# A change to a kernel

A Trainium2 kernel in raw Bass. Each change is traced through the code before it is run; then its result is given, and at the end why.

## The inputs

From the reference program:

~~~python
D_MODEL = 1024
BATCH = 1
SEQ = 256
DEPTH = 1
PLE_DIM = 256
GMLP_WIDTH = 1024
GMLP_GROUPS = 8
GMLP_CHUNK = 128
MOBA_HEADS = 8
MOBA_HEAD_DIM = 128
MOBA_WIDTH = MOBA_HEADS * MOBA_HEAD_DIM
MOBA_BLOCK = 256
MOBA_TOPK = 3
MOBA_QCHUNK = 32
REL_BUCKETS = 32
REL_MAX_DISTANCE = 1024
PEER_HEADS = 8
PEER_N_KEYS = 128
PEER_N_EXPERTS = PEER_N_KEYS * PEER_N_KEYS
PEER_TOPK = 16
PEER_KEY_DIM = 256
PEER_KEY_HALF = PEER_KEY_DIM // 2
PEER_TOK_CHUNK = 128
IN_WIDTHS = (GMLP_WIDTH, GMLP_WIDTH, MOBA_WIDTH, MOBA_WIDTH, MOBA_WIDTH, D_MODEL, D_MODEL)
IN_TOTAL = sum(IN_WIDTHS)
LN_EPS = 1e-5
NEG_INF = -1e30
_first_inputs = first_inputs
_narrow_inputs = first_inputs
DEPTH_2 = 2
N_MIXERS = 3
HEAD_DIM = 64
N_HEADS = D_MODEL // HEAD_DIM
D_FF = 4 * D_MODEL
ROPE_THETA = 10000.0
NORM_EPS = 1e-6
NEG_INF_2 = -1e30
NSA_KV_GROUPS = 4
NSA_CMP_LEN = 32
NSA_CMP_STRIDE = 16
NSA_CMP_HIDDEN = 4 * HEAD_DIM
NSA_SEL_LEN = 64
NSA_TOP_N = 16
NSA_WINDOW = 512
NSA_SEL_QBLOCK = 32
def setup_inputs(seed=0):
    out = dict(first_inputs(seed))
    for name, value in second_inputs(seed + 1).items():
        if name != "x":
            out[name + "_2"] = value
    for name, value in third_inputs(seed + 2).items():
        if name != "x":
            out[name + "_3"] = value
    return out
def setup_inputs(seed=0):
    import zlib
    import numpy as np
    out = dict(_drawn_inputs(seed))
    spreads = {}
    factors = {'norm_g_2': 8.0,
     'nsa_cmp_pos_2': 6.475,
     'fox_b_f_2': 3.433,
     'c_3': 3.462,
     'ada_w_3': 3.309,
     'ada_b_3': 8.0,
     'norm1_w_3': 8.0,
     'norm2_w_3': 8.0,
     'final_norm_w_3': 7.536,
     'm_w_in_3': 7.485,
     'm_i_bias_3': 24.396,
     'm_f_bias_3': 8.0,
     'm_conv_w_3': 8.0,
     'm_conv_b_3': 64.0,
     'm_norm_w_3': 8.0,
     'm_w_out_3': 7.55,
     'h_w_in_3': 6.355,
     'h_norm_w_3': 64.0,
     'h_w_out_3': 6.298,
     'ffn_w_gate_3': 6.019,
     'ffn_w_up_3': 5.619,
     'ffn_w_down_3': 5.657,
     'moe_router_3': 8.0,
     'moe_w_gate_3': 8.0,
     'moe_w_up_3': 7.524,
     'moe_w_down_3': 7.494}
    for name, (base, spread) in spreads.items():
        noise = np.random.default_rng([zlib.crc32(name.encode()), seed]).standard_normal(out[name].shape)
        drawn = base * np.exp(spread * noise) if base else spread * noise
        out[name] = jnp.asarray(drawn.astype(out[name].dtype))
    for name, factor in factors.items():
        out[name] = (out[name] * factor).astype(out[name].dtype)
    return out
~~~

## The kernel

This version passes the check below. Parts that the changes do not touch are left out, as marked.

~~~python
import math
from contextlib import ExitStack, contextmanager
import concourse.bass as bass
import numpy as np
from concourse import mybir
F32 = mybir.dt.float32
F32R = mybir.dt.float32r
BF16 = mybir.dt.bfloat16
U32 = mybir.dt.uint32
ALU = mybir.AluOpType
ACT = mybir.ActivationFunctionType
AX = mybir.AxisListType
P = 128
TOKENS = 256
# ... lines 15 to 25 left out
HEADS_A, HEADS_B, HEADS_C = 8, 16, 8
KEYS, TOPK, PEER_HEADS = 128, 16, 8
GROUPS, REP, HD = 4, 4, 64
# ... lines 29 to 32 left out
PLAIN = 3
# ... lines 34 to 43 left out
LOG_FLOOR = math.log(1e-30)
# ... lines 45 to 68 left out
    def product(w, step=WIDE):
# ... lines 70 to 185 left out
class Chain:
    def __init__(self, eng, sem):
        self.eng, self.sem, self.n = eng, sem, 0
    def __call__(self, ins):
        self.n += 1
        ins.then_inc(self.sem, 1)
        self.eng.wait_ge(self.sem, self.n)
# ... lines 193 to 233 left out
class Parts:
# ... lines 235 to 237 left out
        self.high_ready, self.split, self.block_used = high_ready, split, block_used
# ... lines 239 to 248 left out
    def high(self, act, end):
        for b in range(self.n_high, min(end, len(self.blocks))):
            if self.blocks[b][2] == 0:
                self.stream.wait(act, self.blocks[b][0])
            if b >= self.SLOTS:
                act.wait_ge(self.block_used, b - self.SLOTS + 1)
            act.activation(self.place(self.hi, b), self.raw(b), ACT.Copy).then_inc(self.high_ready, 1)
            self.n_high = b + 1
    def low(self, dve, end):
        for b in range(self.n_low, min(end, len(self.blocks))):
            dve.wait_ge(self.high_ready, b + 1)
            dve.tensor_tensor(self.place(self.lo, b), self.raw(b), self.place(self.hi, b), ALU.subtract).then_inc(self.split, 1)
            self.n_low = b + 1
# ... lines 262 to 279 left out
def build(nc, d, widths, offsets):
    ctx = ExitStack()
    with ctx:
# ... lines 283 to 286 left out
        def sbuf(name, shape, dt=F32, mem=ctx):
            return mem.enter_context(buffer(name, shape, dt))
# ... lines 289 to 291 left out
        def signals(*names):
            stage[0] += 1
            sems = [nc.alloc_semaphore(f"{n}_{stage[0]}") for n in names]
            if former:
                nc.clear_and_free_semaphores(former)
            former[:] = sems
            yield sems
        ring = sbuf("ring", [P, RING, CHUNK])
        x = sbuf("x", [P, TT, D])
        hT = sbuf("hT", [P, DK, TOKENS])
# ... lines 302 to 304 left out
        ones = sbuf("ones", [P, TOKENS])
# ... lines 306 to 354 left out
        PARTS = ("high_ready", "split", "block_used")
# ... lines 356 to 364 left out
        def parts_t(pe, weights, x_parts, at, ready, freed, x_ready=None):
# ... lines 366 to 382 left out
        def parts_n(pe, weights, x_parts, at, ready, freed, x_ready=None):
# ... lines 384 to 419 left out
        spare = sbuf("spare", [P, TT])
# ... lines 421 to 472 left out
        class PreNorm:
            SIGNALS = ("x_var_ready", "x_rstd_ready", "x_scaled", "x_turned", "x_turned_read", "x_act_hi",
# ... lines 475 to 480 left out
            def scale(self, dve):
                for t in range(TT):
                    variance(dve, x_squares, t, x_square_parts[0]).then_inc(self.var_ready, 1)
                for t in range(TT):
                    dve.wait_ge(self.rstd_ready, t + 1)
                    dve.tensor_scalar(self.xhat[:, t, :], x[:, t, :], rstd[:, t:t + 1], None, ALU.mult).then_inc(self.scaled, 1)
# ... lines 487 to 500 left out
            def split(self, dve):
                for b in range(DK):
                    dve.wait_ge(self.turned_read, b + 1)
                    if b % 2:
                        split_block(dve, hT, self.parts, b, self.part_hi, self.ready, b // 2)
                    else:
                        dve.wait_ge(self.act_hi, b // 2 + 1)
                        dve.tensor_tensor(self.parts[1][:, b, :], hT[:, b, :], self.parts[0][:, b, :],
                                          ALU.subtract).then_inc(self.ready, 1)
# ... lines 510 to 535 left out
        def mixers(mem):
            x_parts = token_parts(mem)
            uT, qT, kT = (sbuf(n, [P, DK, TOKENS], mem=mem) for n in ("uT", "qT", "kT"))
# ... lines 539 to 636 left out
            scale = float(P) ** -0.5
# ... lines 638 to 758 left out
        class HeadsT:
            SIGNALS = ("o_high_ready", "o_ready")
# ... lines 761 to 766 left out
            def high(self, act):
                for b in range(4):
                    act.activation(self.parts[0][:, 2 * b:2 * b + 2, :].rearrange("p k n -> p (k n)"), ps[:, 4 + b, :],
                                   ACT.Copy).then_inc(self.high_ready, 1)
            def low(self, dve):
                for b in range(4):
                    dve.wait_ge(self.high_ready, b + 1)
                    o = slice(2 * b, 2 * b + 2)
                    dve.tensor_tensor(self.parts[1][:, o, :].rearrange("p k n -> p (k n)"), ps[:, 4 + b, :],
                                      self.parts[0][:, o, :].rearrange("p k n -> p (k n)"), ALU.subtract).then_inc(self.ready, 2)
# ... lines 777 to 857 left out
        def feed_forward(kind, tiles, act_func, x_parts, gates=1, starts=True, stops=True, scale_by=None, work=None,
                         normalise=None, ahead=None):
# ... lines 860 to 943 left out
                    def step(j, i=None):
                        up(j + 1, i)
                        down(j, i)
# ... lines 947 to 968 left out
                    def step(j, i=None):
                        if kind == "peer" and j % GROUP == 1 and j > GROUP and (i is not None or j < tiles - KEPT + GROUP):
                            next_gates(j, i)
                        act.wait_ge(up_ready, later(j + 1, i))
                        if i is not None or j >= 2:
                            act.wait_ge(hidden_ready, later(j - 1, i))
                        act.activation(act_out[:, j % 2, :], ps[:, j % 2, 0:TOKENS], act_func).then_inc(acted, 1)
                        if i is not None or j + 2 < tiles:
                            split_up(j + 2, i)
                        if i is not None or j + 1 < tiles:
                            split_down(j + 1, i)
# ... lines 980 to 996 left out
                    def step(j, i=None):
                        b = j % 2
                        dve.wait_ge(acted, later(j + 1, i))
                        if i is not None or j >= 2:
                            dve.wait_ge(down_done, later(j - 1, i))
                        if kind == "relu2":
                            ins = dve.tensor_tensor(full[:, b, :], act_out[:, b, :], act_out[:, b, :], ALU.mult)
                        elif kind == "peer":
                            slot = j // GROUP % (KEPT // GROUP)
                            if j % GROUP == 0:
                                before = 16 * (j // KEPT + 1)
                                dve.wait_ge(gates_loaded[slot], before if i is None else i * (16 * turn // KEPT) + before)
                            blocks = lambda ap: ap.rearrange("p (b m) -> p b m", m=SPAN)
                            ins = dve.tensor_tensor(blocks(full[:, b, :]), blocks(act_out[:, b, :]), scale_by[:, slot, :, j % GROUP, :], ALU.mult)
                        elif kind == "swiglu":
                            ins = dve.tensor_tensor(full[:, b, :], act_out[:, b, :], ps[:, b, TOKENS:2 * TOKENS], ALU.mult)
                        else:
                            dve.tensor_tensor(act_out[:, b, :], act_out[:, b, :], scale_by[:, j % EXPERTS, :],
                                              ALU.mult).then_inc(scaled_ready, 1)
                            dve.wait_ge(scaled_ready, later(j + 1, i))
                            ins = dve.tensor_tensor(full[:, b, :], act_out[:, b, :], ps[:, b, TOKENS:2 * TOKENS], ALU.mult)
                        ins.then_inc(full_ready, 1)
                        dve.wait_ge(full_ready, later(j + 1, i))
                        dve.tensor_copy(hidden_hi[:, b, :], full[:, b, :]).then_inc(high_ready, 1)
                        dve.wait_ge(high_ready, later(j + 1, i))
                        dve.tensor_tensor(hidden_lo[:, b, :], full[:, b, :], hidden_hi[:, b, :], ALU.subtract).then_inc(hidden_ready, 1)
                        if i is not None or j + 2 < tiles:
                            split_up(j + 2, i)
                        if i is not None or j + 1 < tiles:
                            split_down(j + 1, i)
# ... lines 1027 to 1040 left out
        def peer(mem):
# ... lines 1042 to 1064 left out
            with ExitStack() as route:
                buf, p = params("peer", route)
                qT = sbuf("qT", [P, groups, TOKENS], mem=route)
# ... lines 1068 to 1410 left out
        def early_down(acted_of, gates, work):
            full = work[:, 1]
            first = stream.taken
            with signals("full_ready", "high_ready", "hidden_ready", "down_done", "down_hi_ready", "down_split") as (
# ... lines 1415 to 1445 left out
                def _(dve):
                    def scale(j):
                        tokens = lambda ap: ap.rearrange("p (b m) -> p b m", m=SPAN)
                        dve.tensor_tensor(tokens(full[:, j % 2, :]), tokens(acted_of(j)), gates[:, j // GROUP, :, j % GROUP, :],
                                          ALU.mult).then_inc(full_ready, 1)
# ... lines 1451 to 1564 left out
        def nsa(mem):
# ... lines 1566 to 1856 left out
            feed_forward("relu2", MLP_TILES, ACT.Relu, x_parts,
                         normalise=lambda *place: PreNorm(lambda b: col("norm_g", DK + b), x_parts, *place))
            post_norm(p["post2"])
        def fox(mem, buf_end):
            buf, p = params("fox", mem)
            x_parts = token_parts(mem)
            with ExitStack() as mix:
                qT = sbuf("qT", [P, DK, TOKENS], mem=mix)
                kT = sbuf("kT", [P, DK, TOKENS], mem=mix)
# ... lines 1866 to 1871 left out
                with signals("params_loaded", "t_ready", "t_read", "n_ready", "n_read", "act_step", "dve_step", "summed",
                             "turned", "decay_copied", "repeated", "repeated_read", "pool_step", "pick_ready", *PARTS, *PreNorm.SIGNALS) as (
                        params_loaded, t_ready, t_read, n_ready, n_read, act_step, dve_step, summed, turned, decay_copied, repeated,
                        repeated_read, pool_step, pick_ready, *sems), ExitStack() as own:
                    weights = weight_parts("t.tttnn", sems[:len(PARTS)], own)
                    norm = PreNorm(lambda b: col("norm_g", 2 * DK + b), x_parts, sems[len(PARTS):], own, xhat=v)
# ... lines 1878 to 1912 left out
                    def _(act):
                        weights.high(act, 4)
                        norm.columns(act)
                        for at in range(n_t):
                            act.wait_ge(t_ready, at + 1)
# ... lines 1918 to 1923 left out
                            act.activation(out, ps[:, at % 4, 0:TOKENS], ACT.Copy,
                                           scale=HD ** -0.5 if b < DK else 1.0).then_inc(t_read, 1)
                            weights.high(act, b + 5)
                            if at == 7:
                                act.wait_ge(act_step, 1)
                                act.activation(forget[:, 1], forget[:, 1], ACT.Exp, scale=-1.0).then_inc(act_step, 1)
                                act.wait_ge(act_step, 2)
                                act.activation(forget[:, 1], forget[:, 1], ACT.Ln, bias=1.0).then_inc(act_step, 1)
# ... lines 1932 to 1937 left out
                    def _(dve):
# ... lines 1939 to 1944 left out
                        dve.scalar_tensor_tensor(forget[:, 1], forget[:, 0], -1.0, forget[:, 0], ALU.mult, ALU.max).then_inc(act_step, 1)
                        weights.low(dve, 12)
                        dve.wait_ge(act_step, 3)
                        step(dve.scalar_tensor_tensor(forget[:, 0], forget[:, 0], 0.0, forget[:, 1], ALU.min, ALU.subtract))
                        dve.tensor_tensor_scan(forget[:, 2], ones[0:HEADS_B, :], forget[:, 0], 0.0, ALU.mult, ALU.add).then_inc(summed, 1)
# ... lines 1950 to 1988 left out
            feed_forward("relu2", MLP_TILES, ACT.Relu, x_parts,
                         normalise=lambda *place: PreNorm(lambda b: col("norm_g", 3 * DK + b), x_parts, *place))
        def add_gated(gate, mixer=None, beside=None, ahead=None):
            with signals("n_ready", "n_read", "y_gated", "x_ready", "ahead_loaded", *PARTS, *(mixer.SIGNALS if mixer else ()),
                         *(beside.SIGNALS if beside else ())) as (
                    n_ready, n_read, y_gated, x_ready, ahead_loaded, *sems), ExitStack() as own:
                x_square_parts[0] = 1 if mixer is None else 2
                if mixer is not None:
                    weights = weight_parts("nn", sems[:len(PARTS)], own)
                    mixer.begin(sems[len(PARTS):], own)
# ... lines 1999 to 2001 left out
                if beside is not None:
                    beside.begin(sems[len(PARTS):])
# ... lines 2004 to 2063 left out
        class GateRows:
            SIGNALS = ("repeated", "repeated_read")
# ... lines 2066 to 2076 left out
            def keep(self, act, t):
                for n in (2 * t, 2 * t + 1):
                    act.wait_ge(self.repeated, n + 1)
                    act.activation(self.gates[n], ps[:, 1 + n % 3, :], ACT.Copy).then_inc(self.repeated_read, 1)
        class Modulation(GateRows):
            SIGNALS = (*GateRows.SIGNALS, "turned", "shifts_kept", "raised")
# ... lines 2083 to 2094 left out
            def keep(self, act, t):
                if t == 0:
                    act.wait_ge(self.turned, 1)
                    for q in range(4):
                        last = act.activation(self.shifts[:, :, :, q],
                                              ps[:, 0, q * ADA_ROWS:(q + 1) * ADA_ROWS].rearrange("p (n m) -> p n m", n=4)[:, :, 0:4],
                                              ACT.Copy)
                    last.then_inc(self.shifts_kept, 1)
                super().keep(act, t)
            def gains(self, pool):
                o, n = offsets["cols"]["norm_w"]
                scale = self.shifts[:, :, 2:4, :].rearrange("p n a q -> p n (a q)")
                pool.wait_ge(self.shifts_kept, 1)
                pool.tensor_tensor(self.gain[:], scale, ones[:, 0:n].rearrange("p (n k) -> p n k", k=DK), ALU.add).then_inc(self.raised, 1)
                pool.wait_ge(self.raised, 1)
                pool.tensor_tensor(self.gain[:], self.gain[:], cols[:, o:o + n].rearrange("p (n k) -> p n k", k=DK), ALU.mult)
        class HeadNorm:
            SIGNALS = ("o_squared", "o_var_ready", "o_rstd_ready", "o_normed", "o_step", "o_turned", "o_high_ready", "o_ready")
# ... lines 2113 to 2122 left out
            def operands(self, dve, weights):
# ... lines 2124 to 2131 left out
                for h in range(HEADS_C + 2):
# ... lines 2133 to 2139 left out
                    if b >= 0:
                        dve.wait_ge(self.high_ready, b + 1)
                        dve.scalar_tensor_tensor(self.parts[1][:, b, :], ps[:, b % 4, 0:TOKENS], col("head_w", self.first_w + b),
                                                 self.parts[0][:, b, :], ALU.mult, ALU.subtract).then_inc(self.ready, 1)
# ... lines 2144 to 2146 left out
            def high(self, act, weights):
                for b in range(DK):
                    act.wait_ge(self.turned, b + 1)
                    act.activation(self.parts[0][:, b, :], ps[:, b % 4, 0:TOKENS], ACT.Copy,
                                   scale=col("head_w", self.first_w + b)).then_inc(self.high_ready, 1)
                    if b in (2, 4):
                        weights.high(act, b // 2 + 2)
            def power(self, pool):
                pool.wait_ge(self.var_ready, 1)
                v = self.var[:].rearrange("p t h -> p (t h)")
                pool.tensor_tensor(v, v, minus_half[:, 0:TT * HEADS_C], ALU.pow).then_inc(self.rstd_ready, 1)
# ... lines 2158 to 2165 left out
        def mlstm(mem, x_parts, normalise):
            qkT = sbuf("qkT", [P, DK, TOKENS], mem=mem)
            v = sbuf("v", [P, TT, D], mem=mem)
            out_gate = sbuf("out_gate", [P, TT, D], mem=mem)
# ... lines 2170 to 2175 left out
            with ExitStack() as conv, signals(
# ... lines 2177 to 2184 left out
                weights = weight_parts("t.tnnnn", sems[:len(PARTS)], conv)
                norm = normalise(x_parts, sems[len(PARTS):], conv, out_gate)
# ... lines 2187 to 2205 left out
                def _(pe):
# ... lines 2207 to 2228 left out
                    def scores(p):
                        for h in (2 * p, 2 * p + 1):
# ... lines 2231 to 2233 left out
                            pe.matmul(ps[:, h % 2, P:TRI], q[:, P:TOKENS], k, start=True, stop=True).then_inc(scored, 1)
# ... lines 2235 to 2262 left out
                def _(act):
# ... lines 2264 to 2266 left out
                    for at in range(DK + 2):
                        act.wait_ge(t_ready, at + 1)
                        if at in (4, 5):
                            act.activation(gate_t[:, at - 4], ps[lanes, at % 4, 0:TOKENS], ACT.Identity,
                                           bias=col("i_bias" if at == 4 else "f_bias", rows=HEADS_C)).then_inc(t_read, 1)
# ... lines 2272 to 2275 left out
                        if at == 8:
                            act.wait_ge(act_step, 1)
                            act.activation(gate_t[:, 0], gate_t[:, 0], ACT.Tanh, scale=1.0 / IGATE_CAP).then_inc(act_step, 1)
                            act.activation(gate_t[:, 2], gate_t[:, 2], ACT.Exp, scale=-1.0).then_inc(act_step, 1)
                            act.wait_ge(act_step, 3)
                            act.activation(gate_t[:, 2], gate_t[:, 2], ACT.Ln, bias=1.0).then_inc(act_step, 1)
# ... lines 2282 to 2292 left out
                    for g, heads in enumerate(halves):
                        weights.high(act, DK + 11 + 4 * g)
                        act.wait_ge(biased, g + 1)
                        act.activation(least[:, heads[0]:heads[-1] + 1, :], top[:, heads[0]:heads[-1] + 1, :], ACT.Exp)
                        for h in heads:
                            for t in range(TT):
                                o = probs[h][:, part[t]]
                                last = act.activation(o, o, ACT.Exp, bias=top[:, h, t:t + 1])
                            if h % 2 == 1:
                                last.then_inc(exped, 1)
                                weights.high(act, DK + 12 + 4 * g if h == heads[1] else 0)
                    weights.high(act, 24)
                    for p in range(n_pairs):
                        act.wait_ge(divided, p + 1)
                        for h in (2 * p, 2 * p + 1):
                            o = probs[h][:, part[1]]
                            act.activation(o, o, ACT.Copy, scale=total[:, h, 1:2]).then_inc(far_ready, 1)
# ... lines 2310 to 2314 left out
                        if p < TT:
                            act.wait_ge(n_read, 4)
                            act.activation(out_gate[:, p, :], out_gate[:, p, :], ACT.Sigmoid)
                @block.vector
                def _(dve):
                    step = Chain(dve, dve_step)
                    norm.scale(dve)
                    weights.low(dve, 1)
                    norm.split(dve)
                    dve.memset(raw[:, :, 0:before], 0.0).then_inc(pad_ready, 1)
                    dve.wait_ge(pad_ready, 1)
                    for b in range(DK):
                        weights.low(dve, b + 5)
                        dve.wait_ge(t_read, b + 1 if b < 4 else b + 3)
                        if b == 4:
                            dve.scalar_tensor_tensor(gate_t[:, 2], gate_t[:, 1], -1.0, gate_t[:, 1], ALU.mult, ALU.max).then_inc(act_step, 1)
# ... lines 2331 to 2337 left out
                    dve.wait_ge(act_step, 4)
                    step(dve.scalar_tensor_tensor(gate_t[:, 1], gate_t[:, 1], 0.0, gate_t[:, 2], ALU.min, ALU.subtract))
                    dve.tensor_tensor_scan(gate_t[:, 3], ones[lanes, :], gate_t[:, 1], 0.0, ALU.mult, ALU.add).then_inc(summed, 1)
                    dve.wait_ge(summed, 1)
                    dve.scalar_tensor_tensor(gate_t[:, 4], gate_t[:, 0], IGATE_CAP, gate_t[:, 3], ALU.mult, ALU.subtract).then_inc(summed, 1)
                    for n in range(4):
                        out = v if n < 2 else out_gate
                        if n in (1, 2):
                            heads = halves[n - 1]
                            some = slice(heads[0], heads[-1] + 1)
                            for h in heads:
                                if h % 2 == 0:
                                    weights.low(dve, DK + 4 * n + 4 + h % 4 // 2)
# ... lines 2351 to 2354 left out
                            weights.low(dve, DK + 4 * n + 6)
# ... lines 2356 to 2359 left out
                            weights.low(dve, DK + 4 * n + 7)
# ... lines 2361 to 2363 left out
                        weights.low(dve, DK + 4 * n + 7)
                        dve.wait_ge(n_ready, n + 1)
                        dve.tensor_copy(out[:, :, n % 2 * WIDE:n % 2 * WIDE + WIDE], bank_n(n)).then_inc(n_read, 1)
                    for p in range(n_pairs):
                        dve.wait_ge(exped, p + 1)
                        s = total[:, 2 * p:2 * p + 2, :]
                        for h in (2 * p, 2 * p + 1):
                            dve.wait_ge(scored, h + 1)
# ... lines 2372 to 2385 left out
                def _(pool):
                    step = Chain(pool, pool_step)
                    norm.power(pool)
                    step(pool.memset(pick[:], 0.0))
                    pool.affine_select(out=pick[:], in_=pick[:], compare_op=ALU.not_equal, fill=1.0, base=0,
                                       pattern=[[-1, HEADS_C], [0, P]], channel_multiplier=1).then_inc(pick_ready, 1)
            return HeadNorm(v, out_gate, 0, x_parts)
        def hgrn2(mem, normalise):
            qT = sbuf("qT", [P, HEADS_C, TOKENS], mem=mem)
            kT = sbuf("kT", [P, HEADS_C, TOKENS], mem=mem)
# ... lines 2396 to 2407 stand in the diff
                @block.sync
                def _(sp):
                    stream.feed(sp, 8)
                @block.tensor
                def _(pe):
                    norm.turn(pe)
                    at = 0
                    for _ in range(4):
                        at = parts_t(pe, weights, x_parts, at, t_ready, t_read, norm.ready if at == 0 else None)
# ... lines 2417 to 2419 left out
                def _(act):
                    weights.high(act, 4)
                    norm.columns(act)
                    for at in range(16):
                        out, func = (qT, ACT.Silu) if at < 8 else (log_f, ACT.Copy)
                        weights.high(act, at + 4)
                        act.wait_ge(t_ready, at + 1)
                        act.activation(out[:, at % 8, :], ps[:, at % 4, 0:TOKENS], func).then_inc(t_read, 1)
# ... lines 2428 to 2443 stand in the diff
                    step = Chain(dve, dve_step)
# ... lines 2445 to 2493 stand in the diff
                            m = pairs_of[:, n, :].rearrange("p (g a w) -> p g a w", a=2, w=half)[:, :, 1, :]
                            step(pool.memset(m, 1.0))
                            step(pool.affine_select(out=m, in_=m, compare_op=ALU.is_ge, fill=0.0, base=0,
                                                    pattern=[[-2 * half, segs], [0, half]], channel_multiplier=1))
                            step(pool.affine_select(out=m, in_=m, compare_op=ALU.is_ge, fill=0.0, base=half - 1,
                                                    pattern=[[2 * half, segs], [0, half]], channel_multiplier=-1))
                        step(pool.tensor_copy(pairs_of[:, 7, :], ident[:]))
# ... lines 2501 to 2527 stand in the diff
                                if n == PLAIN:
                                    dve.wait_ge(kept, 2 * (PLAIN - 1) + t)
                                else:
                                    dve.wait_ge(placed, 2 * (n - PLAIN - 1) + t + 1)
                                for b in range(2):
# ... lines 2533 to 2543 stand in the diff
                                place(n - 1)
                        place(7)
                        place(8)
                    @block.scalar
                    def _(act):
                        def keep(n):
                            half = levels[n]
                            for t in range(TT if n else 1):
                                act.wait_ge(scored, 2 * n + t + 1)
                                for b in range(2):
                                    got = ps[:, 4 * (n % 2) + 2 * t + b, :].rearrange("p (h n) -> p h n", h=4)
                                    if n == 0:
                                        last = act.activation(weight_far[:, 4 * b:4 * b + 4, :], got, ACT.Copy)
                                        continue
                                    for o in range(0, P, 2 * half):
                                        last = act.activation(weight[o:o + half, t, 4 * b:4 * b + 4, o + half:o + 2 * half],
                                                              got[o:o + half, :, o + half:o + 2 * half], ACT.Copy)
                                if n:
# ... lines 2562 to 2580 stand in the diff
                                elif n >= PLAIN + 2:
                                    pe.wait_ge(placed, 2 * (n - 2 - PLAIN) + t + 1)
                                for h in range(HEADS_C):
# ... lines 2584 to 2588 left out
                                    if 0 < n < 8:
                                        out, q_t = (a.rearrange("p (g a w) -> p g a w", a=2, w=levels[n])[:, :, 1, :] for a in (out, q_t))
                                    m = levels[1] if n == 1 else P
# ... lines 2592 to 2594 left out
                                last.then_inc(scored, 1 if n else 2)
                with nc.Block() as block:
                    @block.tensor
                    def _(pe):
                        for h in range(HEADS_C):
                            out = [ps[:, 4 + 2 * t + h // 4, h % 4 * P:h % 4 * P + P] for t in range(TT)]
                            val = [v[:, s, h * P:h * P + P] for s in range(TT)]
# ... lines 2602 to 2607 stand in the diff
                         "placed_ready", "gate_parts_ready", "picked_ready", "tables_ready", "unit_made", "sel_made", "sel_kept",
                         "slot_gate_ready", "gathered", "gather_kept", "up_high", "up_split", "down_high", "down_split",
                         "up_half", "acted", "hid_ready", "turned", "hidden_high", "hidden_ready", "down_done", "y_high", "y_split",
                         "scattered", "dve_step", "pool_step", "router_loaded", "chunk_0", "chunk_1", "chunk_2", "chunk_3", "chunk_4",
                         *PreNorm.SIGNALS) as (
                    logits_ready, nat_ready, nat_high, nat_split, shares_ready, exped, assigned_ready, ranked,
# ... lines 2614 to 2616 left out
                    scattered, dve_step, pool_step, router_loaded, *sems), ExitStack() as own:
# ... lines 2618 to 2653 left out
                act_out = hT[:, 0, :].rearrange("p (a n) -> p a n", a=2)
                hid = hT[:, 1, :].rearrange("p (a n) -> p a n", a=2)
                flat = ring[:].rearrange("p a n -> p (a n)")
                xhat = flat[:, RING * CHUNK - TT * D:].rearrange("p (t n) -> p t n", t=TT)
                norm = normalise(norm_sems, own, xhat)
                block = own.enter_context(nc.Block())
# ... lines 2660 to 2705 left out
                def _(pe):
# ... lines 2707 to 2709 left out
                    for t in range(TT):
                        for k in range(DK):
                            last = pe.matmul(ps[:, 4 + t, 0:EXPERTS], hT[:, k, t * P:t * P + P], router[:, k, :],
# ... lines 2713 to 2821 left out
                def _(dve):
                    step = Chain(dve, dve_step)
                    def up_low(g, half):
                        dve.wait_ge(up_high, 2 * g + half + 1)
                        dve.tensor_tensor(up_part(up_lo, g, half), raw_up(g, half), up_part(up_hi, g, half), ALU.subtract).then_inc(up_split, 1)
# ... lines 2827 to 2840 left out
                    dve.tensor_tensor(share[:], best[:, :, 0:2], best[:, :, 0:1].broadcast_to([P, TT, 2]), ALU.subtract).then_inc(shares_ready, 1)
# ... lines 2842 to 2849 left out
                    for b in range(4):
                        dve.wait_ge(nat_high, b + 1)
                        o = slice(b % 2 * WIDE, b % 2 * WIDE + WIDE)
                        dve.tensor_tensor(nat_lo[:, b // 2, o], ps[:, b, :], nat_hi[:, b // 2, o], ALU.subtract).then_inc(nat_split, 1)
# ... lines 2854 to 2858 left out
                    dve.wait_ge(exped, 1)
# ... lines 2860 to 2881 left out
                    dve.tensor_tensor(share_parts[:, :, :, 1], slot_share[:], share_parts[:, :, :, 0], ALU.subtract).then_inc(gate_parts_ready, 1)
# ... lines 2883 to 2885 left out
                    def down_low(g):
                        dve.wait_ge(down_high, g + 1)
                        dve.tensor_tensor(down_lo[:, g % 2, :], chunk(g)[:, 2 * D:], down_hi[:, g % 2, :], ALU.subtract).then_inc(down_split, 1)
                    def slot_y_low(s):
                        dve.wait_ge(y_high, s + 1)
                        dve.tensor_tensor(halves(slot_y_lo[:]), ps[:, 2:4, :], halves(slot_y_hi[:]), ALU.subtract).then_inc(y_split, 1)
# ... lines 2892 to 2906 left out
                    for g in range(tiles):
                        s, j = g // EXPERT_TILES, g % EXPERT_TILES
                        dve.wait_ge(hidden_high, g + 1)
                        dve.tensor_tensor(hidden_lo[:, g % 2, :], turned_bank, hidden_hi[:, g % 2, :], ALU.subtract).then_inc(hidden_ready, 1)
# ... lines 2911 to 2924 left out
                def _(act):
# ... lines 2926 to 2964 left out
                    act.activation(share[:], share[:], ACT.Exp).then_inc(exped, 1)
# ... lines 2966 to 3002 left out
        def second_and_third(mem):
# ... lines 3004 to 3012 left out
            def norm(n, x_parts, sems, mem, xhat=None):
                return PreNorm(lambda b: gain[:, n, b:b + 1], x_parts, sems, mem,
# ... lines 3015 to 3080 left out
~~~

## The check

Each version is built for the chip and then run in the instruction-level simulator with its race detector on. The run must end, and the outputs must be finite and agree with the reference within bounds. A version can fail by a data race, a semaphore race, a deadlock, NaN or inf, wrong values, a read of memory that it has not written, or a refusal by the build. The simulator fills memory that was never written with NaN and refuses most reads of bytes that still belong to an earlier tile. The race detector takes semaphore waits and drains, with what follows from them, as order. Queue order serves between TensorE's matmuls and transposes, except in the row-tile case below; on another engine it does not order a compute instruction's write after an earlier compute instruction's read, whatever the distance. It also counts as data races, when nothing orders them, two engines on one PSUM bank and 32-partition quadrant, reads included; two matmuls from different row tiles of one tiling mode into one bank and quadrant; and two Pool instructions in which different Q7 cores both read or both write the same 16 partitions, the cores being counted from each operand's start partition. A wait on an engine's compute instruction covers its earlier compute instructions. Most reads of SBUF or PSUM bytes last written under another tensor's name are refused, padding included.

## Change 1, to the kernel above

~~~diff
--- before.py
+++ after.py
@@ -2396,12 +2396,35 @@
             cum = sbuf("cum", [P, HEADS_C, TOKENS], mem=mem)
             v = sbuf("v", [P, TT, D], mem=mem)
             out_gate = sbuf("out_gate", [P, TT, D], mem=mem)
+            decayed = mem.enter_context(ExitStack())
+            q_dec = [sbuf("q_dec", [P, HEADS_C, TOKENS], mem=decayed)]
+            k_dec = [sbuf("k_dec", [P, HEADS_C, TOKENS], mem=decayed)]
+            diff = hT[:].rearrange("p k n -> p (k n)").rearrange("p (a n) -> p a n", a=2)
+            levels = [P >> n for n in range(8)]
+            def split(a, half):
+                return a.rearrange("p h (g a w) -> p (h g) a w", a=2, w=half)
+            def decays(dve, n):
+                half = levels[n]
+                c = split(cum[:], half)
+                ref = c[:, :, 0, half - 1:half].broadcast_to([P, HEADS_C * P // half, half])
+                dve.tensor_tensor(diff[:, 0, :].rearrange("p (g w) -> p g w", w=half), c[:, :, 1, :], ref, ALU.subtract)
+                return dve.tensor_tensor(diff[:, 1, :].rearrange("p (g w) -> p g w", w=half), ref, c[:, :, 0, :], ALU.subtract)
+            def scale_q(dve, n):
+                half = levels[n]
+                e = diff[:].rearrange("p a (g w) -> p a g w", w=half)
+                return dve.tensor_tensor(split(q_dec[n % 2][:], half)[:, :, 1, :], split(qT[:], half)[:, :, 1, :], e[:, 0], ALU.mult)
+            def scale_k(dve, n):
+                half = levels[n]
+                e = diff[:].rearrange("p a (g w) -> p a g w", w=half)
+                return dve.tensor_tensor(split(k_dec[n % 2][:], half)[:, :, 0, :], split(kT[:], half)[:, :, 0, :], e[:, 1], ALU.mult)
             own = ExitStack()
             x_parts = token_parts(own)
-            with own, signals("t_ready", "t_read", "n_ready", "n_read", "g_copied", "act_step", "dve_step", *PARTS, *PreNorm.SIGNALS) as (
-                    t_ready, t_read, n_ready, n_read, g_copied, act_step, dve_step, *sems):
+            with own, signals("t_ready", "t_read", "n_ready", "n_read", "g_copied", "act_step", "dve_step", "diff_ready", "exped",
+                              "scaled", "scored", "kept", "placed", "pool_step", "zeroed", "masks_ready", *PARTS, *PreNorm.SIGNALS) as (
+                    t_ready, t_read, n_ready, n_read, g_copied, act_step, dve_step, diff_ready, exped,
+                    scaled, scored, kept, placed, pool_step, zeroed, masks_ready, *sems):
                 weights = weight_parts("ttttnnnn", sems[:len(PARTS)], own)
-                norm = normalise(x_parts, sems[len(PARTS):], own)
+                norm = normalise(x_parts, sems[len(PARTS):], own, out_gate)
                 log_f = cum
                 soft = hT
                 block = own.enter_context(nc.Block())
@@ -2428,16 +2451,22 @@
                     act.wait_ge(t_read, 16)
                     weights.high(act, 20)
                     act.activation(kT[:], log_f[:], ACT.Sigmoid, scale=-1.0)
+                    weights.high(act, 21)
+                    act.activation(soft[:], log_f[:], ACT.Abs).then_inc(act_step, 1)
                     weights.high(act, 22)
-                    act.activation(soft[:], log_f[:], ACT.Abs).then_inc(act_step, 1)
-                    weights.high(act, 24)
                     act.wait_ge(act_step, 1)
                     act.activation(soft[:], soft[:], ACT.Exp, scale=-1.0).then_inc(act_step, 1)
-                    weights.high(act, 26)
+                    weights.high(act, 23)
                     act.wait_ge(act_step, 2)
                     act.activation(soft[:], soft[:], ACT.Ln, bias=1.0).then_inc(act_step, 1)
+                    weights.high(act, 28)
+                    act.wait_ge(diff_ready, 1)
+                    act.activation(diff[:], diff[:], ACT.Exp).then_inc(exped, 1)
+                    weights.high(act, 31)
+                    act.wait_ge(diff_ready, 2)
+                    act.activation(diff[:], diff[:], ACT.Exp).then_inc(exped, 1)
                     weights.high(act, 32)
-                    act.wait_ge(g_copied, 1)
+                    act.wait_ge(n_read, 4)
                     act.activation(out_gate[:], out_gate[:], ACT.Silu)
                 @block.vector
                 def _(dve):
@@ -2445,49 +2474,56 @@
                     norm.scale(dve)
                     weights.low(dve, 1)
                     norm.split(dve)
-                    for n in range(4):
+                    def keep(n):
                         out = v if n < 2 else out_gate
-                        weights.low(dve, 16 + 4 * n + 7)
                         dve.wait_ge(n_ready, n + 1)
                         dve.tensor_copy(out[:, :, n % 2 * WIDE:n % 2 * WIDE + WIDE], bank_n(n)).then_inc(n_read, 1)
-                        if n == 1:
-                            dve.wait_ge(act_step, 3)
-                            for h in range(0, HEADS_C, 4):
-                                f = log_f[:, h:h + 4, :]
-                                last = dve.scalar_tensor_tensor(f, f, 0.0, soft[:, h:h + 4, :], ALU.min, ALU.subtract)
-                                weights.low(dve, 28 + h // 4)
-                            step(last)
-                            step(dve.tensor_scalar(log_f[:], log_f[:], LOG_FLOOR, None, ALU.max))
-                            weights.low(dve, 30)
-                            for h in range(HEADS_C):
-                                last = dve.tensor_tensor_scan(cum[:, h, :], ones[:], log_f[:, h, :], 0.0, ALU.mult, ALU.add)
-                                if h % 4 == 3:
-                                    weights.low(dve, 31 + h // 4)
-                    dve.wait_ge(n_read, 4)
-                    dve.memset(spare[:], 0.0).then_inc(g_copied, 1)
+                    weights.low(dve, 23)
+                    keep(0)
+                    dve.wait_ge(act_step, 3)
+                    for h in range(0, HEADS_C, 4):
+                        f = log_f[:, h:h + 4, :]
+                        last = dve.scalar_tensor_tensor(f, f, 0.0, soft[:, h:h + 4, :], ALU.min, ALU.subtract)
+                        weights.low(dve, 24 + h // 4)
+                    step(last)
+                    step(dve.tensor_scalar(log_f[:], log_f[:], LOG_FLOOR, None, ALU.max))
+                    for h in range(HEADS_C):
+                        last = dve.tensor_tensor_scan(cum[:, h, :], ones[:], log_f[:, h, :], 0.0, ALU.mult, ALU.add)
+                        if h == 3:
+                            weights.low(dve, 26)
+                    weights.low(dve, 27)
+                    step(last)
+                    keep(1)
+                    decays(dve, 0).then_inc(diff_ready, 1)
+                    weights.low(dve, 29)
+                    dve.wait_ge(exped, 1)
+                    scale_q(dve, 0)
+                    weights.low(dve, 30)
+                    scale_k(dve, 0).then_inc(scaled, 1)
+                    weights.low(dve, 31)
+                    keep(2)
+                    dve.wait_ge(scaled, 1)
+                    decays(dve, 1).then_inc(diff_ready, 1)
+                    weights.low(dve, 32)
+                    keep(3)
                 @block.gpsimd
                 def _(pool):
                     norm.power(pool)
+                    pool.memset(k_dec[0][:, :, P:TOKENS], 0.0)
             with ExitStack() as att:
                 weight = sbuf("weight", [P, TT, HEADS_C, P], mem=att)
                 weight_far = sbuf("weight_far", [P, HEADS_C, P], mem=att)
-                q_dec = sbuf("q_dec", [P, 2, HEADS_C, TOKENS], mem=att)
-                k_dec = sbuf("k_dec", [P, 2, HEADS_C, TOKENS], mem=att)
-                diff = hT[:].rearrange("p k n -> p (k n)").rearrange("p (a n) -> p a n", a=2)
-                levels = [P >> n for n in range(8)]
+                q_dec.append(sbuf("q_dec", [P, HEADS_C, TOKENS], mem=att))
+                k_dec.append(sbuf("k_dec", [P, HEADS_C, TOKENS], mem=att))
                 pair_bits = sbuf("pair_bits", [P, 2, D], mem=att)
                 pairs_of = pair_bits[:, 0, :].rearrange("p (n t) -> p n t", n=8)
                 pairs_bit = pair_bits[:, 1, :].bitcast(U32).rearrange("p (n t) -> p n t", n=8)
-                with signals("diff_ready", "exped", "scaled", "scored", "kept", "placed", "pool_step", "zeroed", "masks_ready") as (
-                        diff_ready, exped, scaled, scored, kept, placed, pool_step, zeroed, masks_ready), nc.Block() as block:
-                    def split(a, half):
-                        return a.rearrange("p h (g a w) -> p (h g) a w", a=2, w=half)
+                with nc.Block() as block:
                     @block.gpsimd
                     def _(pool):
                         step = Chain(pool, pool_step)
-                        pool.memset(k_dec[:, 0, :, P:TOKENS], 0.0).then_inc(zeroed, 1)
                         pool.memset(weight[:], 0.0).then_inc(zeroed, 1)
-                        pool.memset(split(k_dec[:, 1], P // 2)[:, :, 1, :], 0.0).then_inc(zeroed, 1)
+                        pool.memset(split(k_dec[1][:], P // 2)[:, :, 1, :], 0.0).then_inc(zeroed, 1)
                         step(pool.memset(pairs_of, 0.0))
                         for n, half in enumerate(levels[1:]):
                             segs = P // (2 * half)
@@ -2501,27 +2537,6 @@
                         pool.tensor_copy(pairs_bit, pairs_of).then_inc(masks_ready, 1)
                     @block.vector
                     def _(dve):
-                        step = Chain(dve, dve_step)
-                        def decays(n):
-                            half = levels[n]
-                            c = split(cum[:], half)
-                            ref = c[:, :, 0, half - 1:half].broadcast_to([P, HEADS_C * P // half, half])
-                            if n >= 1:
-                                dve.wait_ge(scaled, n)
-                            dve.tensor_tensor(diff[:, 0, :].rearrange("p (g w) -> p g w", w=half), c[:, :, 1, :], ref, ALU.subtract)
-                            dve.tensor_tensor(diff[:, 1, :].rearrange("p (g w) -> p g w", w=half), ref, c[:, :, 0, :],
-                                              ALU.subtract).then_inc(diff_ready, 1)
-                        def scale(n):
-                            half = levels[n]
-                            dve.wait_ge(exped, n + 1)
-                            if n >= 2:
-                                dve.wait_ge(scored, 2 * (n - 2) + 2)
-                            if n in (2, 3):
-                                dve.wait_ge(zeroed, 2 * n - 3)
-                            e = diff[:].rearrange("p a (g w) -> p a g w", w=half)
-                            dve.tensor_tensor(split(q_dec[:, n % 2], half)[:, :, 1, :], split(qT[:], half)[:, :, 1, :], e[:, 0], ALU.mult)
-                            dve.tensor_tensor(split(k_dec[:, n % 2], half)[:, :, 0, :], split(kT[:], half)[:, :, 0, :], e[:, 1],
-                                              ALU.mult).then_inc(scaled, 1)
                         def place(n):
                             for t in range(TT):
                                 dve.wait_ge(scored, 2 * n + t + 1)
@@ -2533,11 +2548,17 @@
                                     got = ps[:, 4 * (n % 2) + 2 * t + b, :].rearrange("p (h n) -> p h n", h=4)
                                     last = dve.copy_predicated(weight[:, t, 4 * b:4 * b + 4, :], spread(pairs_bit[:, n - 1, :], 1, 4), got)
                                 last.then_inc(placed, 1)
-                        decays(0)
-                        for n in range(8):
-                            scale(n)
+                        for n in range(1, 8):
+                            dve.wait_ge(exped, n + 1)
+                            if n >= 2:
+                                dve.wait_ge(scored, 2 * (n - 2) + 2)
+                            if n == 3:
+                                dve.wait_ge(zeroed, 2)
+                            scale_q(dve, n)
+                            scale_k(dve, n).then_inc(scaled, 1)
                             if n + 1 < 8:
-                                decays(n + 1)
+                                dve.wait_ge(scaled, n + 1)
+                                decays(dve, n + 1).then_inc(diff_ready, 1)
                             if n == PLAIN + 1:
                                 dve.wait_ge(masks_ready, 1)
                             if n > PLAIN:
@@ -2562,19 +2583,20 @@
                                     last.then_inc(kept, 1)
                             if n == 0:
                                 last.then_inc(kept, 2)
-                        for n in range(8):
+                        keep(0)
+                        for n in range(2, 8):
                             act.wait_ge(diff_ready, n + 1)
                             act.activation(diff[:], diff[:], ACT.Exp).then_inc(exped, 1)
                             if n == 2:
-                                act.wait_ge(zeroed, 2)
-                            if 1 <= n <= PLAIN:
+                                act.wait_ge(zeroed, 1)
+                            if n <= PLAIN:
                                 keep(n - 1)
                     @block.tensor
                     def _(pe):
                         for n in range(9):
                             if n < 8:
                                 pe.wait_ge(scaled, n + 1)
-                            q, k = (q_dec[:, n % 2], k_dec[:, n % 2]) if n < 8 else (qT, kT)
+                            q, k = (q_dec[n % 2], k_dec[n % 2]) if n < 8 else (qT, kT)
                             for t in range(TT):
                                 if 2 <= n < PLAIN + 2:
                                     pe.wait_ge(kept, 2 * (n - 2) + t + 1)
@@ -2602,6 +2624,7 @@
                             pe.matmul(out[0], weight[:, 0, h, :], val[0], start=True, stop=True, skip_group_check=True)
                             pe.matmul(out[1], weight_far[:, h, :], val[0], start=True, stop=False, skip_group_check=True)
                             pe.matmul(out[1], weight[:, 1, h, :], val[1], start=False, stop=True, skip_group_check=True)
+            decayed.close()
             return HeadNorm(v, out_gate, DK, token_parts(mem))
         def mixture(normalise, scratch):
             with signals("logits_ready", "nat_ready", "nat_high", "nat_split", "shares_ready", "exped", "assigned_ready", "ranked",
~~~

### Trace

1. Hunks in order.
 - Allocation: `q_dec[0]`, `k_dec[0]` ([P, 8, 256] fp32, 8 KiB per partition each) move ahead of `own`, on the new stack `decayed`. `diff` (alias of `hT`), `levels`, `split`, `decays`, `scale_q`, `scale_k` become shared helpers.
 - Semaphores: the nine of the second stage join the first `signals` call; the second call goes. `normalise` gets `out_gate` as a fourth argument.
 - ACT, first block: new `weights.high` bounds, two Exp passes over `diff`, `n_read` 4 in place of `g_copied`.
 - DVE, first block: the n loop becomes `keep(0..3)` with the scan, levels 0 and 1 of the decays and level 0 of the scaling between. Pool gains the memset of `k_dec[0]`, without an increment.
 - Second block: `q_dec[1]`, `k_dec[1]` are appended; `zeroed` now counts 1 (weight), 2 (`k_dec[1]`). DVE runs n = 1..7, ACT runs `keep(0)` then n = 2..7, PE indexes lists.
 - `decayed.close()` before `HeadNorm`.

2. Semaphore lifetime. `signals` clears `former` only on entry of a later call, and nothing printed follows its `yield sems`. The removed inner call was the only one between the blocks, so `diff_ready`, `exped`, `scaled` carry their values into the second block. The name list and the unpacking list agree: sixteen names, then `*sems`. `g_copied` is left unused. `Chain(pool, pool_step)` starts from an unused semaphore.

3. Shapes. At n = 0, half = 128, so `split` gives g = 1 and 8 rows; `HEADS_C * P // half` = 8. At n = 1, half = 64: 16 rows, and 8·128/64 = 16. `diff[:, 0, :]` has 1024 elements = 8·128 = 16·64. `q_dec[n % 2][:]` has the same three dims as the old `q_dec[:, n % 2]`. All are SBUF operands on DVE, from partition 0.

4. Could `decays(dve, 0)` overwrite `soft` (the same `hT`) too early? ACT's last write is Ln, `act_step` 3, which DVE waits for. DVE's last read is the second `scalar_tensor_tensor`, and `step(last)` waits for it; that also covers the first. `cum` is scanned in place over `log_f`; the second `step(last)` waits for head 7's scan before `decays` reads it. The Trainium skill's vector page warns that a same-engine read after write needs a semaphore; those steps supply it.

5. Operands of `scale_q(dve, 0)`: `diff` needs `exped` 1, waited for. `qT` was written by ACT's Silu for at < 8, and `kT` by Sigmoid, both before the awaited Exp on ACT; a wait on an engine's compute instruction covers its earlier compute instructions. `scale_k` increments `scaled` to 1; `dve.wait_ge(scaled, 1)` stands before `decays(dve, 1)`, so `diff` is not overwritten under the reads. ACT's second Exp waits for `diff_ready` 2, which follows that. No gap here.

6. Can the weights deadlock? `SLOTS` is left out; the earlier loop `weights.high(act, at + 4)` before `t_ready` suits 4, taken as the tight case. Block b then needs `block_used` ≥ b − 3.
 - DVE `low(23)`: block 22 needs block 18 used, which is split by then. ACT makes it in `high(23)`, before Ln. `keep(0)` needs blocks 16–19 split: held.
 - DVE then waits for `act_step` 3; Ln precedes `high(28)`, so it arrives. `low(24)` to `low(27)` need blocks 23..26, allowed by blocks 19..22 used, all split.
 - `keep(1)` needs block 23 split: done by `low(24)`. `diff_ready` 1 follows.
 - `low(29)` needs block 28, made in `high(31)` after ACT's `diff_ready` 1; that increment is already issued. Block 28 needs block 24 used; any bank wait of PE on `n_read` 1 or 2 is met.
 - `low(31)` needs block 30: block 26 used, split. `keep(2)` needs 27 split: done. `diff_ready` 2 lets ACT reach `high(32)`, DVE `low(32)`, `keep(3)`, and `n_read` 4 frees Silu.
 Every wait has its increment ahead of it.

7. `out_gate` as `xhat`: same shape [P, TT, D] as `self.xhat[:, t, :]` needs, and `mlstm` passes its gate buffer the same way. DVE writes it in `norm.scale`, PE turns it; `keep(2)` overwrites after `n_ready` 3, a later PE instruction. Matmuls complete in program order, so the reads are over. Silu waits for `n_read` 4, now directly on the copies, so the removed memset of `spare` carried nothing else there.

8. Pool's `memset(k_dec[0][:, :, P:TOKENS])` has lost its increment, and DVE n = 2 has lost `zeroed` 1. Is the memset ordered before `scale_k(dve, 2)`, which writes in 128:256, and before PE's reads? In the first block DVE writes only tokens 0:128 of it, disjoint. The second block starts after the first ends. The last block's PE reads `weight` and `weight_far`, written by ACT and DVE, with no wait printed before the matmuls; `Modulation.gains` likewise ends a Pool stream without an increment. Block exit thus appears to order engines; its code is not printed.

9. Second block by hand. DVE n = 1: `exped` 2 is met, writes slot 1, `scaled` 2, waits for it, `decays` 2, `diff_ready` 3. ACT: `keep(0)` needs `scored` 1; PE n = 0 needs `scaled` 1, already there, giving `scored` 2. Then ACT takes `diff_ready` 3, `exped` 3. DVE n = 2: `scored` 2 clears slot 0 of PE. ACT n = 2 waits for `zeroed` 1, the weight memset, before `keep(1)`. n = 3: `scored` 4, `zeroed` 2 (`k_dec[1]`), `keep(2)`. Last, n = 7: `exped` 8, `scored` 12, no further decays. PE n = 2 takes `kept` 1 and 2 from `keep(0)`. Counts agree.

10. Unwritten bytes? At n = 1 PE uses `m = levels[1]`, 64 keys, so the odd halves of `k_dec[1]` wait until n = 3, after `zeroed` 2. `q_dec` from n = 1 on is read through the a = 1 view, which `scale_q` writes. For slot 0 of `k_dec`, level 0 fills 0:128 and the memset 128:256. PE's exact slices at n = 0 are left out.

11. Space and stacks: the first phase gains 16 KiB and drops the norm's own 8 KiB buffer; the total cannot be formed. `own` and `att` close before `decayed`, so release is last in, first out. Two live tensors are named `q_dec`; the allocator's naming is left out.

12. Weighing: no fault found in the printed lines. The riskiest new access is Pool's unsignalled memset of `k_dec[0]`, closed by the end of the first `nc.Block()`. Remaining doubt lies in space and the repeated name. A pass is expected.

Verdict before the run: it passes the check (chance of passing: 83 in 100).

### Result

The version passed the check. It also gave the right result on a Trainium2 chip.

## Why change 1 passed

A near version read memory that it had not written, or went out of bounds:

~~~text
RuntimeError: Attempt to read data for sbuf tensor k_dec_2 (id: 215) accessed memory that's potentially conflicting with
  - weight_hi_11 (line 288, 
~~~

From that version to this one:

~~~diff
--- before.py
+++ after.py
@@ -2524,4 +2524,5 @@
                         step = Chain(pool, pool_step)
                         pool.memset(weight[:], 0.0).then_inc(zeroed, 1)
+                        pool.memset(split(k_dec[1][:], P // 2)[:, :, 1, :], 0.0).then_inc(zeroed, 1)
                         step(pool.memset(pairs_of, 0.0))
                         for n, half in enumerate(levels[1:]):
@@ -2552,4 +2553,6 @@
                             if n >= 2:
                                 dve.wait_ge(scored, 2 * (n - 2) + 2)
+                            if n == 3:
+                                dve.wait_ge(zeroed, 2)
                             scale_q(dve, n)
                             scale_k(dve, n).then_inc(scaled, 1)
~~~

The easiest place to break is slot 1 of `k_dec`. `k_dec.append(sbuf("k_dec", ...))` gives it bytes that the first phase's weight parts held. At n = 1, `scale_k` writes only tokens 0:64 of each 128, and `m = levels[1] if n == 1 else P` points to 64 keys read there. At n = 3, half = 16: it writes 0:16, 32:48, 64:80 and 96:112 of each 128, so 80:96 and 112:128 would not yet be written, while `P` keys are due. The reading matmul's line is left out.

`pool.memset(split(k_dec[1][:], P // 2)[:, :, 1, :], 0.0).then_inc(zeroed, 1)` fills 64:128. It is the second increment of `zeroed`, after `weight`. `dve.wait_ge(zeroed, 2)` at n = 3 keeps it ahead of `scale_k`'s writes in the same bytes. PE waits for `scaled` 4, which follows that wait.

The near version lacks exactly this memset and wait. Its message says that a read of `k_dec_2` met bytes of `weight_hi_11`; `k_dec_2` is slot 1: the lines that differ fill and guard only that slot, and with them the run passes. The deciding rule, from the check and the message, is that most reads of bytes last written under another tensor's name are refused. What that read gives on a chip is not shown.

The trace in hindsight. The forecast was right. Step 10 decided it: it placed the unwritten odd halves of `k_dec[1]` between n = 1 and n = 3 and closed them with `zeroed` 2, the very lines that the near version lacks. Step 9 gives the matching order. The final weighing instead named the `k_dec[0]` memset as the riskiest access; that came from step 8's inference about block exit, whose code is left out.

The recounts hold: 16 names, `scored` 12 and `exped` 8 at n = 7.

Among the steps resting on left-out lines: 6 (`SLOTS` taken as 4), 8 (block exit), 9 (`scored` 2 after n = 0 needs `last.then_inc(scored, 1 if n else 2)` to run once there, though it is printed inside the t loop), 10 (PE's n = 0 slices), 11 (space, naming, the norm's dropped 8 KiB). The run settles the doubts on space, the repeated name and the order of the `k_dec[0]` memset.

To carry over. When a scratch buffer moves or is split so that one half takes freed bytes, check for each level which elements are written against which are read, and that a zero fill covers the rest and is awaited before both the partial writes over it and the reads.
